# A change to a kernel

A Trainium2 kernel in Tile for eight cores. Each change is traced through the code before it is run; then its result is given, and at the end why.

## The inputs

From the reference program:

~~~python
D_MODEL = 1024
BATCH = 1
SEQ = 256
DEPTH = 2
CTX_LEN = 256
GRID_W = 64
EPS = 1e-6
CONV_W = D_MODEL // 4
CONV_K = 31
MLSTM_DH = 64
MLSTM_W = D_MODEL // 4
MLSTM_HEADS = MLSTM_W // MLSTM_DH
MLSTM_CHUNK = 64
DIFF_DH = 64
DIFF_DV = 2 * DIFF_DH
DIFF_W = D_MODEL // 2
DIFF_HEADS = DIFF_W // DIFF_DV
MIX_W = CONV_W + MLSTM_W + DIFF_W
Q_BLOCK = 128
ROPE_BASE = 10000.0
AXIS_ROT = DIFF_DH // 2
IN_SIZES = (2 * CONV_W, MLSTM_W, MLSTM_W, MLSTM_W, MLSTM_W, 4 * MLSTM_HEADS, 2 * DIFF_HEADS * DIFF_DH, 2 * DIFF_HEADS * DIFF_DH, DIFF_W)
IN_W = sum(IN_SIZES)
PEER_HEADS = 8
PEER_DK = 128
N_KEYS = 128
N_EXPERTS = N_KEYS * N_KEYS
PEER_TOPK = 16
TOKEN_BLOCK = 128
kernel_name = "hybrid_conv_mlstm_diffattn_peer_block"
_drawn_inputs = setup_float32
def setup_float32(seed: int = 0) -> dict:
    key = jax.random.key(0)
    ks = jax.random.split(key, 24)
    f32 = jnp.float32
    def nrm(k, shape, scale):
        return jax.random.normal(k, shape, f32) * scale
    gate_offset = jnp.array([0.0, 3.0, 0.0, 3.0], f32)[None, :, None]
    return {
        "x": nrm(ks[0], (BATCH, SEQ, D_MODEL), 1.0),
        "c": nrm(ks[1], (BATCH, D_MODEL), 1.0),
        "ctx": nrm(ks[2], (BATCH, CTX_LEN, D_MODEL), 1.0),
        "c_ctx": nrm(ks[3], (D_MODEL,), 1.0),
        "ada_w": nrm(ks[4], (DEPTH, D_MODEL, 6 * D_MODEL), 0.5 * D_MODEL ** -0.5),
        "ada_b": nrm(ks[5], (DEPTH, 6 * D_MODEL), 0.02),
        "norm1_g": 1.0 + nrm(ks[6], (DEPTH, D_MODEL), 0.02),
        "norm2_g": 1.0 + nrm(ks[7], (DEPTH, D_MODEL), 0.02),
        "w_in": nrm(ks[8], (DEPTH, D_MODEL, IN_W), D_MODEL ** -0.5),
        "conv_w": nrm(ks[9], (DEPTH, CONV_K, 1, CONV_W), CONV_K ** -0.5),
        "conv_b": nrm(ks[10], (DEPTH, CONV_W), 0.02),
        "conv_ln_g": 1.0 + nrm(ks[11], (DEPTH, CONV_W), 0.02),
        "conv_ln_b": nrm(ks[12], (DEPTH, CONV_W), 0.02),
        "mlstm_gate_b": gate_offset + nrm(ks[13], (DEPTH, 4, MLSTM_HEADS), 0.5),
        "mlstm_norm_g": 1.0 + nrm(ks[14], (DEPTH, MLSTM_DH), 0.02),
        "diff_lambda": nrm(ks[15], (DEPTH, 4, DIFF_DH), 0.1),
        "diff_norm_g": 1.0 + nrm(ks[16], (DEPTH, DIFF_DV), 0.02),
        "w_out": nrm(ks[17], (DEPTH, MIX_W, D_MODEL), MIX_W ** -0.5),
        "peer_wq": nrm(ks[18], (DEPTH, D_MODEL, PEER_HEADS * PEER_DK), D_MODEL ** -0.5),
        "peer_keys": nrm(ks[19], (DEPTH, PEER_HEADS, 2, N_KEYS, PEER_DK // 2), (PEER_DK // 2) ** -0.5),
        "peer_u": nrm(ks[20], (DEPTH, N_EXPERTS, D_MODEL), D_MODEL ** -0.5),
        "peer_v": nrm(ks[21], (DEPTH, N_EXPERTS, D_MODEL), PEER_HEADS ** -0.5),
        "final_g": 1.0 + nrm(ks[22], (D_MODEL,), 0.02),
    }
def setup_float32(seed=0):
    import zlib
    import numpy as np
    out = dict(_drawn_inputs(seed))
    spreads = {}
    factors = {'norm1_g': 5.138,
     'norm2_g': 4.378,
     'conv_b': 7.519,
     'conv_ln_g': 8.0,
     'conv_ln_b': 8.0,
     'mlstm_norm_g': 8.0,
     'diff_lambda': 8.0,
     'diff_norm_g': 7.298,
     'final_g': 2.828}
    for name, (base, spread) in spreads.items():
        noise = np.random.default_rng([zlib.crc32(name.encode()), seed]).standard_normal(out[name].shape)
        drawn = base * np.exp(spread * noise) if base else spread * noise
        out[name] = jnp.asarray(drawn.astype(out[name].dtype))
    for name, factor in factors.items():
        out[name] = (out[name] * factor).astype(out[name].dtype)
    return out
def setup_inputs():
    return {k: jnp.asarray(v).astype(jnp.bfloat16) for k, v in setup_float32(0).items()}
~~~

## The kernel

This version passes the check below. Parts that the changes do not touch are left out, as marked.

~~~python
import math
import numpy as np
import ml_dtypes
from concourse import mybir
import concourse.bass as bass
from concourse.kernels.custom_comms.mesh import (
    tile_mesh_allgather_device,
    tile_mesh_alltoall_device,
)
A = mybir.AluOpType
AF = mybir.ActivationFunctionType
AX = mybir.AxisListType
f32 = mybir.dt.float32
bf = mybir.dt.bfloat16
# ... lines 15 to 83 left out
def bc(ap, shape):
    return ap.to_broadcast(shape)
# ... lines 86 to 88 left out
def _kernel(tc, ins, outs):
    nc = tc.nc
    V, S, T, G = nc.vector, nc.scalar, nc.tensor, nc.gpsimd
# ... lines 92 to 94 left out
    with tc.sbuf_pool(name="cp", bufs=1) as C, tc.sbuf_pool(name="wp", bufs=1) as W, \
# ... lines 96 to 99 left out
        def pu(dt=f32, w=512):
            return PS.tile([128, w], dt, name="pu", tag="pu", bufs=2)
# ... lines 102 to 142 left out
        ident = C.tile([128, 128], bf, name="ident")
        nc.scalar.dma_start(out=ident[:], in_=con["id"][:, :])
# ... lines 145 to 159 left out
        rows = C.tile([98, 128], bf, name="rows")
        G.memset(rows[:], 0.0)
# ... lines 162 to 173 left out
        def addrows(key, ap2d, eng=G):
            n = ap2d.shape[0]
            eng.dma_start(out=rows[pos[0]:pos[0] + n, :], in_=ap2d)
# ... lines 177 to 188 left out
        G.dma_start(out=rows[64:66, 0:32], in_=ins["conv_b"][:, :])
        RO["cb"] = 64
        G.dma_start(out=rows[96:98, 0:64], in_=ins["mlstm_norm_g"][:, :])
# ... lines 192 to 222 left out
        def make_wif(l):
            tg = fh()
            tv = tg[:, 0:256].rearrange("p (k q c) -> p k q c", q=2, c=16)
            for q in range(2):
                G.tensor_tensor(tv[:, :, q], wins[l][:, :, 544:560],
                                bc(fl[:, 6 + 16 * q:22 + 16 * q].unsqueeze(1), [128, 8, 16]), A.mult)
            ws = sm(16)
            V.tensor_reduce(ws[:].rearrange("p (k q) -> p k q", q=2), tv, AX.X, A.add)
            wif = wt([128, 8, 128], bf, "wif", "wif")
            G.tensor_copy(wif[:].rearrange("p k (q c) -> p k q c", q=2),
                          bc(ws[:].rearrange("p (k q) -> p k q", q=2).unsqueeze(3), [128, 8, 2, 64]))
            wifs[l] = wif
# ... lines 235 to 237 left out
        code = pkt[:, 680:734].bitcast(i32)
# ... lines 239 to 308 left out
        def u_fill(l, n, engs="VS"):
            for _ in range(n):
                i = unext[l]
                if i >= 16:
                    return
                if UT[l] is None:
                    UT[l] = wt([128, 8, 2048], bf, "UT", "UT")
                u_load(l, i + 1)
                unext[l] += 1
                pt = pu(bf, 1024)
                for k in range(8):
                    T.transpose(pt[:, 128 * k:128 * k + 128], ust[l, i][:, 128 * k:128 * k + 128], ident[:])
                dst = UT[l][:, :, 128 * i:128 * i + 128]
                src = pt[:].rearrange("p (k j) -> p k j", k=8)
                if engs[i % len(engs)] == "V":
                    V.tensor_copy(dst, src)
                else:
                    S.activation(dst, src, AF.Copy)
                if i not in ublk:
                    u_load(l, uld[l] + 1)
        cp_ = pu(bf, 1024)
        T.transpose(cp_[:, 0:16], crow[:], ident[0:16, 0:16])
# ... lines 331 to 336 left out
        V.reciprocal(sg[:], sg[:])
        V.tensor_tensor(sg[:], sg[:], cT[:], A.mult)
        s4 = C.tile([128, 4, 8], f16, name="s4")
        sgv = sg[:].rearrange("p (v k) -> p v k", v=2)
        V.tensor_copy(s4[:, 0:2, :], sgv)
        V.tensor_tensor(s4[:, 2:4, :], sgv, s4[:, 0:2, :], A.subtract)
        xT = C.tile([128, 2, 8, 32], f32, name="xT")
        xp = pu(bf, 1024)
        for k in range(8):
            T.transpose(xp[:, 64 * k:64 * k + 64], xin[:, 128 * k:128 * k + 128], ident[0:64, 0:64])
        V.tensor_copy(xT[:].rearrange("p h k u -> p k h u"), xp[:, 0:512].rearrange("p (k h u) -> p k h u", k=8, h=2))
        ion = C.tile([128, 128], i32, name="ion")
        G.iota(ion[:], pattern=[[1, 128]], base=0, channel_multiplier=0)
        ix = C.tile([128, 128, 8], f16, name="ix")
        G.tensor_copy(ix[:], bc(ion[:].unsqueeze(2), [128, 128, 8]))
        bd = C.tile([128, 128], bf, name="bd")
        G.memset(bd[:], 0.0)
        G.memset(bd[0:64, 0:64], 1.0)
        G.memset(bd[64:128, 64:128], 1.0)
        UB = C.tile([128, 2, 284], f16, name="UB")
        G.memset(UB[:], 0.0)
        w1 = C.tile([64, 512], f32, name="w1")
        G.memset(w1[32:64, :], 1.0)
        w2 = C.tile([64, 512], f32, name="w2")
        G.memset(w2[0:32, :], 1.0 / 32)
        vS = C.tile([128, 4, 65], f16, name="vS")
        G.memset(vS[:], 1.0)
        id16 = C.tile([128, 128], f16, name="id16")
        G.tensor_copy(id16[:], ident[:])
        vec = C.tile([128, 98], f32, name="vec")
        def vcol(key, l, n):
            return vec[:, RO[key] + l * n:RO[key] + (l + 1) * n]
        def rsq(out, in_, scale, n):
            t = sm(n)
            S.activation(t[:], in_, AF.Ln, scale=scale, bias=eps[:])
            S.activation(out, t[:], AF.Exp, scale=-0.5)
        def pstat(xv, nh, eng="S"):
            NT = 32 * nh
            sq = fr(bf, 1024)
            sqv = sq[:, 0:8 * NT].rearrange("p (h k u) -> p h k u", k=8, u=32)
            if eng == "S":
                S.activation(sqv, xv, AF.Square)
            else:
                V.tensor_tensor(sqv, xv, xv, A.mult)
            pss = pu()
            for k in range(8):
                T.matmul(pss[:, 0:NT].rearrange("p (h u) -> p h u", h=nh), lhsT=onesb[:], rhs=sqv[:, :, k, :],
                         start=(k == 0), stop=(k == 7))
            rs = sm(64)
            rsq(rs[:, 0:NT], pss[:, 0:NT], 1.0 / 1024, NT)
            return rs[:, 0:NT].rearrange("p (h u) -> p h u", h=nh)
        def rep_k(ap, nh):
            return [bc(ap[:, h, :].unsqueeze(1), [128, 8, 32]) for h in range(nh)]
        modS = {}
        modc = [C.tile([128, 6, 2], f32, name="mod%d" % l) for l in range(2)]
        def mod_mm(l):
            pm = pu()
            for ct in range(6):
                for k in range(8):
                    T.matmul(pm[:, 4 * ct:4 * ct + 4], lhsT=ada[l, k // 4][:, k % 4, 128 * ct:128 * ct + 128],
                             rhs=s4[:, :, k], start=(k == 0), stop=(k == 7))
            mod = modc[l]
            pv = pm[:, 0:24].rearrange("p (c v) -> p c v", v=4)
            V.tensor_tensor(mod[:], pv[:, :, 0:2], bc(abT[:, 6 * l:6 * l + 6].unsqueeze(2), [128, 6, 2]), A.add)
            V.tensor_tensor(mod[:], pv[:, :, 2:4], mod[:], A.add)
            gather([mod[:].rearrange("p c v -> p (c v)")])
        def warm(n):
            b = pu()
            for _ in range(n):
                T.matmul(b[:].rearrange("p (a b) -> p a b", b=8), lhsT=id16[:], rhs=ix[:, 0:64, :], start=True, stop=True)
        def mchunk(l, m):
            return modT[l][:, 8 * m:8 * m + 8, :].rearrange("p k v -> p v k")
        A1 = [None, None]
        A2 = [None, None]
        def make_A(l, which=(0, 1)):
            for q, (nm, lst, m) in enumerate((("n1", A1, 1), ("n2", A2, 4))):
                if q not in which:
                    continue
                t = C.tile([128, 2, 8], f32, name="A_%s%d" % (nm, l))
                V.scalar_tensor_tensor(t[:], mchunk(l, m), 1.0, bc(vcol(nm, l, 8).unsqueeze(1), [128, 2, 8]),
# ... lines 417 to 423 stand in the diff
            V.tensor_tensor(xnv[:, h], xT[:, h], rep_k(rs0, 2)[h], A.mult)
# ... lines 425 to 431 stand in the diff
        warm(8)
        hTt = {}
# ... lines 434 to 444 stand in the diff
            cw4 = sm(256, bf)
            pc = pu()
            for l in range(2):
                G.tensor_copy(cw4[0:32, 128 * l:128 * l + 128].rearrange("p (g c) -> p g c", g=4),
                              bc(cwr[:, l, :].unsqueeze(1), [32, 4, 32]))
                T.matmul(pc[:, 32 * l:32 * l + 32], lhsT=cw4[0:32, 128 * l:128 * l + 128], rhs=ident[0:32, 0:32],
                         start=True, stop=True)
            wsel = sm(16)
            for g in range(4):
                V.tensor_copy(wsel[32 * g:32 * g + 32, :].rearrange("p (l j) -> p l j", l=2),
                              pc[32 * g:32 * g + 32, 0:64].rearrange("p (l j g) -> p l j g", l=2, g=4)[:, :, :, g])
            for l in range(2):
                CW[l] = wt([128, 8, 128], bf, "CW", "CW%d" % l)
                V.tensor_tensor(CW[l][:], bc(em.unsqueeze(1), [128, 8, 128]),
                                bc(wsel[:, 8 * l:8 * l + 8].unsqueeze(2), [128, 8, 128]), A.mult)
        gsel = C.tile([128, 4, 16], f32, name="gsel")
        ifb = C.tile([128, 4], f32, name="ifb")
        nlam = C.tile([128, 2], f32, name="nlam")
        gd = C.tile([128, 2], f32, name="gd")
        def make_ifb():
            V.tensor_scalar(cbm[:], vec[:, RO["cb"]:RO["cb"] + 2], fl[:, 2:3], None, A.mult)
            for l in range(2):
                for q in range(2):
                    V.tensor_tensor(gsel[:, 2 * l + q, :], gb[:, 16 * l:16 * l + 16],
                                    fl[:, 6 + 16 * q:22 + 16 * q], A.mult)
            V.tensor_reduce(ifb[:], gsel[:], AX.X, A.add)
        def make_small():
            lpr = fh()
            dlv = dl[:].rearrange("p (a b d) -> p a b d", a=4, b=2)
            V.tensor_tensor(lpr[:].rearrange("p (a d) -> p a d", a=4), dlv[:, :, 0, :], dlv[:, :, 1, :], A.mult)
            lsum = sm(4)
            V.tensor_reduce(lsum[:], lpr[:].rearrange("p (a d) -> p a d", a=4), AX.X, A.add)
            lex = sm(4)
            S.activation(lex[:], lsum[:], AF.Exp)
            for l in range(2):
                li = 0.8 - 0.6 * math.exp(-0.3 * l)
                V.tensor_tensor(nlam[:, l:l + 1], lex[:, 2 * l + 1:2 * l + 2], lex[:, 2 * l:2 * l + 1], A.subtract)
                V.tensor_scalar(nlam[:, l:l + 1], nlam[:, l:l + 1], -li, None, A.add)
                V.tensor_scalar(gd[:, l:l + 1], vcol("dng", l, 1), 1.0 - li, None, A.mult)
        KT = [None, None]
        def make_keys(l):
            KT[l] = wt([128, 8, 128], bf, "KT", "KT")
            kp = pu(bf, 1024)
            for h in range(8):
                T.transpose(kp[:, 128 * h:128 * h + 128], keyr[l][:, h, :, :].rearrange("p a d -> p (a d)"), ident[:])
            S.activation(KT[l][:], kp[:].rearrange("p (h n) -> p h n", h=8), AF.Copy)
        def mod_hl(xnv, nh, h0, Am, shc, hi, lo):
            for h in range(nh):
                V.tensor_tensor(xnv[:, h], xnv[:, h], bc(Am[:, h0 + h].unsqueeze(2), [128, 8, 32]), A.mult)
                V.tensor_tensor(xnv[:, h], xnv[:, h], bc(shc[:, h0 + h].unsqueeze(2), [128, 8, 32]), A.add)
                S.activation(hi[:, h], xnv[:, h], AF.Copy)
                V.tensor_tensor(lo[:, h], xnv[:, h], hi[:, h], A.subtract)
        def modnorm(xv, nh, h0, Am, shc, hi, lo):
            xa = fr()
            xav = xa[:, 0:256 * nh].rearrange("p (h k u) -> p h k u", k=8, u=32)
            sq = fr(bf, 1024)
            sqv = sq[:, 0:256 * nh].rearrange("p (h k u) -> p h k u", k=8, u=32)
            S.activation(sqv, xv, AF.Square)
            for h in range(nh):
                V.tensor_tensor(xav[:, h], xv[:, h], bc(Am[:, h0 + h].unsqueeze(2), [128, 8, 32]), A.mult)
            pss = pu()
            NT = 32 * nh
            for k in range(8):
                T.matmul(pss[:, 0:NT].rearrange("p (h u) -> p h u", h=nh), lhsT=onesb[:], rhs=sqv[:, :, k, :],
                         start=(k == 0), stop=(k == 7))
            rs = sm(64)
            rsq(rs[:, 0:NT], pss[:, 0:NT], 1.0 / 1024, NT)
            rv = rs[:, 0:NT].rearrange("p (h u) -> p h u", h=nh)
            for h in range(nh):
                V.tensor_tensor(xav[:, h], xav[:, h], bc(rv[:, h].unsqueeze(1), [128, 8, 32]), A.mult)
                V.tensor_tensor(xav[:, h], xav[:, h], bc(shc[:, h0 + h].unsqueeze(2), [128, 8, 32]), A.add)
                S.activation(hi[:, h], xav[:, h], AF.Copy)
            for h in range(nh):
                V.tensor_tensor(lo[:, h], xav[:, h], hi[:, h], A.subtract)
        hs0 = wt([128, 2, 2, 8, 32], f16, "hs", "GS", 2)
        make_A(0, (0,))
        mod_hl(xnv, 2, 0, A1[0], mchunk(0, 0), hs0[:, 0], hs0[:, 1])
        gather([hs0[:, a, hf].rearrange("p k u -> p (k u)") for hf in range(2) for a in range(2)])
        win_rest(after(hs0[0:1, 1, 1, 7, 31:32]))
        ld(out=dl[:], in_=ins["diff_lambda"][:, :, :].rearrange("l g h -> (l g h)").partition_broadcast(128))
# ... lines 525 to 546 left out
        def snd_begin(s):
            if s.l not in srt:
                srt[s.l] = wt([128, 4, 8, 4, 32], f16, "sr", "GS", 2)
            s.snd, s.rcv = srt[s.l][:, 2 * s.hf], srt[s.l][:, 2 * s.hf + 1]
            begin([s.rcv.rearrange("p r a t -> p r (a t)")])
# ... lines 552 to 560 left out
        def p_qk(s):
            s.pQK = ps()[:, 0:256]
            proj(s, s.pQK, lambda k: s.w[:, k, 0:128], [0, 1], True, True)
# ... lines 564 to 592 left out
        def m_rope(s):
            pSw = pu()
# ... lines 595 to 604 left out
        def m_scan(s):
# ... lines 606 to 612 left out
            on = bc(one1[0:64, :], [64, 256])
            ze = bc(zer1[0:64, :], [64, 256])
# ... lines 615 to 625 left out
        def m_scan2(s):
            c0 = s.c0
            Bn, c_, nf, nb, ze, init, keep = s.scan
            V.tensor_tensor_scan(nf, c_, ze, init(2), A.max, A.max)
            V.tensor_tensor_scan(nb[:, ::-1], c_[:, ::-1], ze, init(3), A.max, A.max)
            keep(2, nf[:, 255:256])
            keep(3, nb[:, 0:1])
            if s.q:
                nfs = fh()
                S.mul(nfs[32:64, :], nf[32:64, :], fl[32:64, 4:5])
                V.scalar_tensor_tensor(w2[32:64, c0:c0 + 256], nb[32:64, :], fl[32:64, 5:6], nfs[32:64, :], A.mult, A.add)
                s.mt = fh()
                V.scalar_tensor_tensor(s.mt[32:64, :], w2[32:64, c0:c0 + 256], -32.0, Bn[32:64, :], A.mult, A.add)
# ... lines 639 to 687 left out
                else:
                    V.tensor_copy(dst, u16[0:32, 0:256])
        def m_emt(s):
            pm4 = pu()
            for i in range(2):
                T.matmul(pm4[:, i:i + 1], lhsT=s.mt[32:33, 128 * i:128 * i + 128], rhs=one1[32:33, :],
                         start=True, stop=True)
            s.emt = sm(4)
            S.activation(s.emt[:, 0:2], pm4[:, 0:2], AF.Exp, scale=-1.0)
        def m_weight(s, j0):
            if j0 == 0:
                s.mP = wt([128, 4 if s.hf else 2, 256], f16, "mP", "mP%d" % s.hf)
            pD, pSm = ps(), ps()
            inseg = s.hf == 0 or j0 == 2
            t = slice(s.c0, s.c0 + 256)
            for z in range(2):
                j = j0 + z
                o = pD[:, 256 * z:256 * z + 256]
                T.matmul(o, lhsT=w1[:, 128 * j:128 * j + 128], rhs=w2[:, t], start=True, stop=not inseg)
                if inseg:
                    T.matmul(o, lhsT=ident[:], rhs=mkt[:, z, :], start=False, stop=True)
                T.matmul(pSm[:, 256 * z:256 * z + 256], lhsT=mkT[:, 128 * j:128 * j + 128], rhs=s.mqT, start=True, stop=True)
            dj = fr()
            S.activation(dj[:], pD[:], AF.Exp)
            V.tensor_tensor(s.mP[:, j0:j0 + 2, :].rearrange("p j t -> p (j t)"), pSm[:], dj[:], A.mult)
        def m_trans(s):
            s.PT = wt([128, 2 * (s.hf + 1), 256], f16, "PT", "PT%d" % s.hf)
            for i in range(2):
                pt = pu(f16, 1024)
                for kt in range(s.nk // 128):
                    T.transpose(pt[:, 128 * kt:128 * kt + 128], s.pr[i][:, 128 * kt:128 * kt + 128], id16[:])
                src = pt[:, 0:s.nk].rearrange("p (k q) -> p k q", q=128)
                dst = s.PT[:, :, 128 * i:128 * i + 128]
                if i % 2 == 0:
                    V.tensor_copy(dst, src)
                else:
                    S.activation(dst, src, AF.Copy)
        def slot(s, j):
            return s.snd[:, :, j, :]
        def pview(ap):
            return ap.rearrange("p (s u) -> p s u", s=8)
        def m_conv(s):
            s.pCO = ps()
            for j in range(8):
                T.matmul(s.pCO[:, 0:256], lhsT=CW[s.l][:, j, :], rhs=UB[:, s.hf, 4 * j:4 * j + 256],
                         start=(j == 0), stop=(j == 7))
            S.activation(slot(s, 1), pview(s.pCO[:, 0:256]), AF.Identity, bias=cbm[:, s.l:s.l + 1])
            pOg = pu()
            T.matmul(pOg[:, 0:256], lhsT=em[64:96, :], rhs=s.oS[64:96, :], start=True, stop=True)
            S.activation(slot(s, 2), pview(pOg[:, 0:256]), AF.Copy)
        def m_out(s):
            pN = ps()
            n = 2 * (s.hf + 1)
            for i in range(2):
                for j in range(n):
                    T.matmul(pN[:, 65 * i:65 * i + 65], lhsT=s.mP[:, j, 128 * i:128 * i + 128], rhs=vS[:, j, :],
                             start=(j == 0), stop=(j == n - 1))
            pO = s.pCO[:, 256:512]
            for kt in range(n):
                T.matmul(pO, lhsT=vd[:, kt, :], rhs=s.PT[:, kt, :], start=(kt == 0), stop=(kt == n - 1))
            pNv = pN[:, 0:130].rearrange("p (i c) -> p i c", c=65)
            den = sm(4)
            S.activation(den[:, 0:2], pNv[:, :, 64], AF.Abs)
            V.tensor_tensor(den[:, 0:2], den[:, 0:2], s.emt[:, 0:2], A.max)
            V.reciprocal(den[:, 0:2], den[:, 0:2])
            h2m = fh(f16, 512)
            h2v = h2m[:, 0:256].rearrange("p (i g e) -> p i g e", g=2, e=64)
            for g in range(2):
                V.tensor_tensor(h2v[:, :, g, :], pNv[:, :, 0:64], bc(den[:, 0:2].unsqueeze(2), [128, 2, 64]), A.mult)
            S.activation(slot(s, 3), pview(pO), AF.Copy)
            s.h2v = h2v
        def m_out2(s):
            h2v = s.h2v
            ph = pu(f16, 1024)
            for i in range(2):
                T.transpose(ph[:, 128 * i:128 * i + 128], h2v[:, i, :, :].rearrange("p g e -> p (g e)"), id16[:])
            V.tensor_scalar(slot(s, 0), pview(ph[:, 0:256]), fl[:, 3:4], None, A.mult)
            a2a(s.snd.rearrange("p s a t -> p s (a t)"))
        NT = 32
        def t_stat(s):
# ... lines 768 to 776 stand in the diff
            rv = s.rcv.rearrange("p (h s) a t -> p h s a t", s=2)
            V.scalar_tensor_tensor(odv, rv[:, :, 1, 3, :], nlam[:, l:l + 1], rv[:, :, 0, 3, :], A.mult, A.add)
            sq = fh(bf, 512)
            s.sq2 = sq2 = fh()
            V.tensor_tensor(sq[:, 2 * NT:6 * NT], od[:, 0:4 * NT], od[:, 0:4 * NT], A.mult)
            S.activation(sq2[:, 0:2 * NT].rearrange("p (q t) -> p q t", q=2), s.yc, AF.Square)
            S.activation(sq[:, 0:2 * NT].rearrange("p (q t) -> p q t", q=2), s.hsm, AF.Square)
            V.tensor_copy(sq2[:, 2 * NT:4 * NT].rearrange("p (q t) -> p q t", q=2), s.yc)
            s.pst = pst = ps()
            T.matmul(pst[:, 2 * NT:6 * NT], lhsT=onesb[:], rhs=sq[:, 2 * NT:6 * NT], start=True, stop=True)
            for q in range(2):
                T.matmul(pst[:, 6 * NT:7 * NT], lhsT=ones[:], rhs=sq2[:, (2 + q) * NT:(3 + q) * NT],
                         start=(q == 0), stop=(q == 1))
            for q in range(2):
                T.matmul(pst[:, 7 * NT:8 * NT], lhsT=ones[:], rhs=sq2[:, q * NT:(q + 1) * NT],
                         start=(q == 0), stop=(q == 1))
            T.matmul(pst[:, 0:2 * NT], lhsT=bd[:], rhs=sq[:, 0:2 * NT], start=True, stop=True)
        def t_mix(s):
            l, pst, od, sq2 = s.l, s.pst, s.od, s.sq2
            rs = fh()
            mu = sm(32)
            mu2 = sm(32)
            s.mix = mix = wt([128, 8, NT], f16, "mix", "mix", 2)
            ez = fh()
            S.activation(ez[:, 2 * NT:4 * NT].rearrange("p (q t) -> p q t", q=2), s.og, AF.Exp, scale=-1.0)
            S.activation(rs[:, 2 * NT:6 * NT], pst[:, 2 * NT:6 * NT], AF.Ln, scale=1.0 / 128, bias=eps[:])
            S.activation(rs[:, 2 * NT:6 * NT], rs[:, 2 * NT:6 * NT], AF.Exp, scale=-0.5)
            V.tensor_scalar(mu[:], pst[:, 6 * NT:7 * NT], 1.0 / 256, None, A.mult)
            V.tensor_tensor(mu2[:], mu[:], mu[:], A.mult)
            V.scalar_tensor_tensor(mu2[:], pst[:, 7 * NT:8 * NT], 1.0 / 256, mu2[:], A.mult, A.subtract)
            V.tensor_scalar(mu2[:], mu2[:], 0.0, None, A.max)
            S.activation(rs[:, 6 * NT:7 * NT], mu2[:], AF.Ln, bias=eps[:])
            S.activation(rs[:, 6 * NT:7 * NT], rs[:, 6 * NT:7 * NT], AF.Exp, scale=-0.5)
            S.activation(rs[:, 0:2 * NT], pst[:, 0:2 * NT], AF.Ln, scale=1.0 / 64, bias=eps[:])
            S.activation(rs[:, 0:2 * NT], rs[:, 0:2 * NT], AF.Exp, scale=-0.5)
            z = fh()
            zv = z[:, 0:2 * NT].rearrange("p (q t) -> p q t", q=2)
            ycs = sq2[:, 2 * NT:4 * NT].rearrange("p (q t) -> p q t", q=2)
            V.tensor_tensor(zv, ycs, bc(mu[:].unsqueeze(1), [128, 2, NT]), A.subtract)
            V.scalar_tensor_tensor(mix[:, 4:8, :].rearrange("p h t -> p (h t)"), od[:, 0:4 * NT], gd[:, l:l + 1],
                                   rs[:, 2 * NT:6 * NT], A.mult, A.mult)
            V.tensor_tensor(zv, zv, bc(rs[:, 6 * NT:7 * NT].unsqueeze(1), [128, 2, NT]), A.mult)
            for q in range(2):
                V.tensor_scalar(zv[:, q, :], zv[:, q, :], vcol("clg", l, 2)[:, q:q + 1], vcol("clb", l, 2)[:, q:q + 1],
                                A.mult, A.add)
            S.activation(ez[:, 0:2 * NT], z[:, 0:2 * NT], AF.Exp, scale=-1.0)
            S.activation(ez[:, 0:4 * NT], ez[:, 0:4 * NT], AF.Ln, bias=one1[:])
            S.activation(ez[:, 0:4 * NT], ez[:, 0:4 * NT], AF.Exp, scale=-1.0)
            hr = fh()
            hrv = hr[:, 0:2 * NT].rearrange("p (q t) -> p q t", q=2)
            V.tensor_tensor(hrv, s.hsm, rs[:, 0:2 * NT].rearrange("p (q t) -> p q t", q=2), A.mult)
            V.scalar_tensor_tensor(mix[:, 2:4, :].rearrange("p q t -> p (q t)"), hr[:, 0:2 * NT], vcol("mng", l, 1),
                                   ez[:, 2 * NT:4 * NT], A.mult, A.mult)
            V.tensor_tensor(mix[:, 0:2, :], zv, ez[:, 0:2 * NT].rearrange("p (q t) -> p q t", q=2), A.mult)
        def resid(s, pd, m, n0=0, n1=8):
            l, h = s.l, s.hf
            tmp = fh()
            tv = tmp[:, 0:32 * (n1 - n0)].rearrange("p (k u) -> p k u", u=32)
            V.tensor_tensor(tv, pd, bc(mchunk(l, m)[:, h, n0:n1].unsqueeze(2), [128, n1 - n0, 32]), A.mult)
            V.tensor_tensor(xT[:, h, n0:n1], xT[:, h, n0:n1], tv, A.add)
        def t_out(s):
            l, mix = s.l, s.mix
            py = ps()
            for ks in ((4, 5, 6, 7), (2, 3), (0, 1)):
                for d in range(8):
                    for k in ks:
                        T.matmul(py[:, NT * d:NT * d + NT], lhsT=wo[l][k // 4][:, k % 4, 128 * d:128 * d + 128], rhs=mix[:, k, :],
                                 start=(k == 4 and d == 0), stop=(k == 1 and d == 7))
            resid(s, py[:, 0:256].rearrange("p (k u) -> p k u", k=8), 2)
            _tap("xm%d%d" % (l, s.hf), xT[:, s.hf])
        def h2_begin(s):
            if s.l == 0:
                if 0 not in h2Tt:
                    h2Tt[0] = wt([128, 2, 8, 8, 32], f16, "h2T", "X3")[:]
                s.h2T = h2Tt[0][:, s.hf]
            else:
                s.h2T = slot9([128, 8, 8, 32], f16, "h2T", "W0")
            begin([s.h2T.rearrange("p r k u -> p r (k u)")])
        def h2_send(s):
            s.h2 = wt([128, 2, 1, 8, 32], f16, "h2", "h2", 2)
# ... lines 857 to 866 left out
        def H(s, n, eng="S"):
            for _ in range(n):
# ... lines 869 to 872 left out
                while unext[s.l] <= i:
                    u_fill(s.l, 1, "VS")
# ... lines 875 to 926 left out
        def e_top(s):
# ... lines 928 to 931 left out
            for z in range(2):
                en = fh()
                V.scalar_tensor_tensor(en[:].bitcast(i32).rearrange("p (r n) -> p r n", n=128),
                                       psc[z][:, 0:128 * HG].bitcast(i32).rearrange("p (r n) -> p r n", n=128), -128,
                                       bc(ion[:].unsqueeze(1), [128, HG, 128]), A.bitwise_and, A.bitwise_or)
# ... lines 937 to 942 left out
            for a in range(2):
                S.activation(itx[a][:].rearrange("p (j h k) -> p j h k", h=HG, k=16),
                             bc(itv[:, :, a, :].rearrange("p h j -> p j h").unsqueeze(3), [128, 16, HG, 16]), AF.Copy)
        def e_cand(s):
# ... lines 947 to 950 left out
            for a0, na, nbb in CAND:
                o = cv[:, :, c0_:c0_ + na * nbb].rearrange("p h (a b) -> p h a b", b=nbb)
                V.tensor_tensor(o, bc(stv[:, :, 0, a0:a0 + na].unsqueeze(3), [128, HG, na, nbb]),
                                bc(stv[:, :, 1, 0:nbb].unsqueeze(2), [128, HG, na, nbb]), A.add)
                c0_ += na * nbb
            V.scalar_tensor_tensor(cv.bitcast(i32), cv.bitcast(i32), -256,
                                   bc(code.unsqueeze(1), [128, HG, NCAND]), A.bitwise_and, A.bitwise_or)
# ... lines 958 to 963 left out
            V.tensor_tensor(gxv, bv, bc(bv[:, :, 0:1], [128, HG, 16]), A.subtract)
# ... lines 965 to 973 left out
            V.tensor_tensor(X3[:, 2, :].rearrange("p (h k) -> p h k", k=16), gxv,
                            bc(gs[:, 0:HG].unsqueeze(2), [128, HG, 16]), A.mult)
            for a in range(2):
                eq = fh(f16, 512)
                e3 = eq[:].rearrange("p (j m z) -> p j m z", j=16, z=8)
                V.tensor_tensor(e3, bc(abf[:, HK * a:HK * a + HK].rearrange("p (m z) -> p m z", z=8).unsqueeze(1), [128, 16, HK // 8, 8]),
                                bc(ix[:, 0:16, :].unsqueeze(2), [128, 16, HK // 8, 8]), A.is_equal)
# ... lines 981 to 986 left out
        def e_sel(s):
            _tap("X3%d%d" % (s.l, s.hf), s.X3[:])
            pid3 = pu()
            for q in range(3):
                for g in range(NG):
                    T.matmul(pid3[HK * g:HK * g + HK, NT * q:NT * q + NT], lhsT=s.X3[:, q, :],
                             rhs=id16[:, NT * g:NT * g + NT], start=True, stop=True)
            s.K3 = M.tile([128, 3, NT], f16, name="K3", tag="K3", bufs=2)
            V.tensor_copy(s.K3[:], pid3[:, 0:3 * NT].rearrange("p (q t) -> p q t", q=3))
        def wmul(s):
            for n0 in range(0, 16, 4):
                av = s.act[:, n0:n0 + 4, :].rearrange("p i (r u) -> p i r u", u=32)
                V.tensor_tensor(av, av, s.GR[:, :, n0:n0 + 4, :].rearrange("p r i u -> p i r u"), A.mult)
        def g_chunk(s, c4):
            if c4 == 0:
                s.GS = wt([128, 128, 32], f16, "GSt", "GS", 2)
            tb = 8 * c4
            Ae = fr(f16, 1024)
            Be = fr(f16, 1024)
            Av = Ae[:].rearrange("p (i t) -> p i t", t=8)
            Bv = Be[:].rearrange("p (i t) -> p i t", t=8)
            def kc(q):
                return bc(s.K3[:, q, tb:tb + 8].unsqueeze(1), [128, 128, 8])
            V.tensor_tensor(Av, kc(0), ix[:], A.is_equal)
            V.tensor_tensor(Bv, kc(1), ix[:], A.is_equal)
            V.tensor_tensor(Av, Av, kc(2), A.mult)
            s.AB = Av, Bv
        def g_mm(s, c4):
            Av, Bv = s.AB
            for b2 in range(2):
                pg = ps()
                for t in range(4):
                    T.matmul(pg[:, 128 * t:128 * t + 128], lhsT=Bv[:, :, 4 * b2 + t], rhs=Av[:, :, 4 * b2 + t],
                             start=True, stop=True)
                tt = 8 * c4 + 4 * b2
                S.activation(s.GS[:, :, tt:tt + 4].rearrange("p i t -> p t i"),
                             pg[:].rearrange("p (t i) -> p t i", t=4), AF.Copy)
        def g_send(s):
            a2a(s.GS[:].rearrange("p (s i) u -> p s (i u)", s=8))
        def pr_begin(q0, q1):
            PR = wt([128, 8, 2 * (q1 - q0), 32], f16, "PR", "GR", 2)
            begin([PR[:].rearrange("p r d t -> p r (d t)")])
            return PR
        def out_piece(s, qs, fill=()):
            nd = 2 * len(qs)
            q0 = min(qs)
            PO = wt([128, 8, nd, 32], f16, "PO", "GS", 2)
            for q in qs:
                for d in range(2):
                    pd = ps()
                    for i in range(16):
                        T.matmul(pd[:, 0:256], lhsT=Vq[s.l, q][:, i, 128 * d:128 * d + 128],
                                 rhs=s.act[:, i, :], start=(i == 0), stop=(i == 15))
                    dst = PO[:, :, 2 * (q - q0) + d, :]
                    src = pd[:, 0:256].rearrange("p (s u) -> p s u", u=32)
                    if d % 2 == 0:
                        V.tensor_copy(dst, src)
                    else:
                        S.activation(dst, src, AF.Copy)
            a2a(PO[:].rearrange("p s d t -> p s (d t)"))
        def in_piece(s, PR, q0, q1):
            nd = 2 * (q1 - q0)
            pdl = ps()
            for r in range(8):
                T.matmul(pdl[:, 0:32 * nd], lhsT=id16[:], rhs=PR[:, r].rearrange("p d t -> p (d t)"),
                         start=(r == 0), stop=(r == 7))
            resid(s, pdl[:, 0:32 * nd].rearrange("p (k u) -> p k u", u=32), 5, 2 * q0, 2 * q1)
        def next_begin(hf):
            t = wt([128, 8, 2, 8, 32], f16, "hT", H_TAG[1][0] if hf == 0 else "X1")
            hTt[1, hf] = t
            begin([t[:, :, a].rearrange("p r k u -> p r (k u)") for a in range(2)])
        def next_h(hf):
            hs = wt([128, 2, 1, 8, 32], f16, "hs1", "h2", 2)
            modnorm(xT[:, hf:hf + 1], 1, hf, A1[1], mchunk(1, 0), hs[:, 0], hs[:, 1])
            gather([hs[:, a, 0].rearrange("p k u -> p (k u)") for a in range(2)])
        c, x = half(0, 0), half(0, 1)
        snd_begin(c)
        hv_begin(c)
        gate = after(c.hT[0:1, 7, 1, 7, 31:32])
        load_wo(0, gate)
        hv_begin(x)
        p_if(c)
        g_if(c)
        p_qk(c)
        p_m(c)
# ... lines 1072 to 1119 stand in the diff
        h2_begin(c)
        t_out(c)
        make_keys(0)
        h2_send(c)
        t_stat(x)
        gate = after(c.h2T[0:1, 7, 7, 31:32])
        load_ada(1, 0, gate)
        load_ada(1, 1)
        load_v(0, 2)
        load_v(0, 3)
        h2_begin(x)
        e_q(c)
        t_mix(x)
        e_begin(c)
        e_begin(x)
        H(c, 2)
        e_scores(c)
        t_out(x)
        H(c, 2)
        h2_send(x)
        e_top(c)
        H(c, 4)
        mod_begin(1)
        H(c, 2)
        e_q(x)
        e_scores(x)
        mod_mm(1)
        make_A(1)
        gate = after(x.h2T[0:1, 7, 7, 31:32])
        load_v(0, 0, gate)
        load_v(0, 1)
        load_win(1)()
        load_keys(1)
        gr_begin(c)
        H(c, 4)
        e_cand(c)
        H(c, 2)
        e_sel(c)
        x.raw = True
        for c4 in range(4):
            g_chunk(c, c4)
            H(x, 1)
            g_mm(c, c4)
        e_top(x)
        e_cand(x)
        g_send(c)
        H(x, 3)
        gelu(c, 8)
        gelu(x, 16)
        gr_begin(x)
        H(x, 4)
        e_sel(x)
        for c4 in range(4):
            g_chunk(x, c4)
            H(x, 2)
            g_mm(x, c4)
        wmul(c)
        g_send(x)
        H(x, 16)
        S.preload_act_table_set("natural_log_exp_and_others")
        PRc = pr_begin(0, 4)
        u_load(1, 3)
        make_wif(1)
        out_piece(c, (2, 3, 0, 1))
        wmul(x)
        PRx = pr_begin(2, 4)
        out_piece(x, (2, 3))
        in_piece(c, PRc, 0, 4)
        next_begin(0)
        next_h(0)
        PRy = pr_begin(0, 2)
        ublk.clear()
        u_fill(1, 2, "VS")
        out_piece(x, (0, 1))
        c1 = half(1, 0)
        hv_begin(c1)
        p_if(c1)
        p_qk(c1)
        p_m(c1)
        in_piece(x, PRx, 2, 4)
# ... lines 1200 to 1207 left out
        m_scan2(c1)
        m_val(c1)
        u_fill(1, 2, "VS")
# ... lines 1211 to 1220 left out
        p_qk(x)
# ... lines 1222 to 1226 left out
        m_scan2(x)
# ... lines 1228 to 1232 left out
        u_fill(1, 3, "VS")
        m_emt(x)
        m_weight(x, 0)
        m_softn(x)
        m_weight(x, 2)
# ... lines 1238 to 1243 left out
        u_fill(1, 3, "VS")
        t_stat(x)
        u_fill(1, 2, "VS")
        t_mix(x)
# ... lines 1248 to 1250 left out
        u_fill(1, 3, "VS")
# ... lines 1252 to 1287 left out
        V.tensor_tensor(xov, xv, bc(rs[:, 0].unsqueeze(1), [128, 8, 32]), A.mult)
        ob = fh(bf, 512)
        obv = ob[:, 0:256].rearrange("p (k t) -> p k t", k=8)
        V.tensor_tensor(obv, xov, bc(vcol("fg", 0, 8).unsqueeze(2), [128, 8, 32]), A.mult)
        pf = ps(bf, 1024)
        for k in range(8):
            T.transpose(pf[0:32, 128 * k:128 * k + 128], obv[:, k, :], ident[:])
# ... lines 1295 to 1298 left out
~~~

## The check

Each version is built for the chip and then run in the instruction-level simulator with its race detector on. The run must end, and the outputs must be finite and agree with the reference within bounds. A version can fail by a data race, a semaphore race, a deadlock, NaN or inf, wrong values, a read of memory that it has not written, or a refusal by the build. The simulator fills memory that was never written with NaN and refuses most reads of bytes that still belong to an earlier tile. Tile gives a tile its slot at its first write; tiles of one tag take their slots in the order in which the code first writes them, while other ready work may be reordered; a deadlock over slots is found when the kernel is built. The race detector takes semaphore waits and drains, with what follows from them, as order. Queue order serves between TensorE's matmuls and transposes, except in the row-tile case below; on another engine it does not order a compute instruction's write after an earlier compute instruction's read, whatever the distance. It also counts as data races, when nothing orders them, two engines on one PSUM bank and 32-partition quadrant, reads included; two matmuls from different row tiles of one tiling mode into one bank and quadrant; and two Pool instructions in which different Q7 cores both read or both write the same 16 partitions, the cores being counted from each operand's start partition. A wait on an engine's compute instruction covers its earlier compute instructions. Most reads of SBUF or PSUM bytes last written under another tensor's name are refused, padding included.

## Change 1, to the kernel above

~~~diff
--- before.py
+++ after.py
@@ -417,7 +417,6 @@
                                        A.add, A.mult)
                 lst[l] = t
         rs0 = pstat(xT[:], 2, "V")
-        make_wif(0)
         xn = fr()
         xnv = xn[:].rearrange("p (h k u) -> p h k u", k=8, u=32)
         for h in range(2):
@@ -425,7 +424,13 @@
         ap_ = pu(bf, 1024)
         T.transpose(ap_[:, 0:12], abr[:], ident[0:12, 0:12])
         V.tensor_copy(abT[:], ap_[:, 0:12])
+        V.tensor_copy(rows[64:66, 32:128].rearrange("p (g c) -> p g c", g=3), bc(rows[64:66, 0:32].unsqueeze(1), [2, 3, 32]))
+        V.tensor_copy(rows[96:98, 64:128], rows[96:98, 0:64])
+        vp = pu(bf, 1024)
+        T.transpose(vp[:, 0:98], rows[:], ident[0:98, 0:98])
+        V.tensor_copy(vec[:], vp[:, 0:98])
         mod_mm(0)
+        make_wif(0)
         gate = after(modc[0][0:1, 0, 0:1])
         gate(pkt[0:1, 0:1])
         ld(out=pkt[:], in_=con["pk"][bass.ds(pid, 1), :, :].rearrange("o p k -> (o p) k"))
@@ -434,11 +439,6 @@
         for hf in range(2):
             hTt[0, hf] = wt([128, 8, 2, 8, 32], f16, "hT", H_TAG[0][hf])
         begin([hTt[0, hf][:, :, a].rearrange("p r k u -> p r (k u)") for hf in range(2) for a in range(2)])
-        V.tensor_copy(rows[64:66, 32:128].rearrange("p (g c) -> p g c", g=3), bc(rows[64:66, 0:32].unsqueeze(1), [2, 3, 32]))
-        V.tensor_copy(rows[96:98, 64:128], rows[96:98, 0:64])
-        vp = pu(bf, 1024)
-        T.transpose(vp[:, 0:98], rows[:], ident[0:98, 0:98])
-        V.tensor_copy(vec[:], vp[:, 0:98])
         CW = [None, None]
         cbm = C.tile([128, 2], f32, name="cbm")
         def make_conv():
@@ -768,9 +768,9 @@
             l = s.l
             s.p1 = p1 = ps()
             p1v = p1[:, 0:6 * NT].rearrange("p (q a t) -> p q a t", q=2, a=3)
-            for q in range(2):
-                for rr in range(4):
-                    T.matmul(p1v[:, q], lhsT=id16[:], rhs=s.rcv[:, 4 * q + rr, 0:3, :], start=(rr == 0), stop=(rr == 3))
+            rq = s.rcv.rearrange("p (q r) a t -> p q r a t", q=2)
+            for rr in range(4):
+                T.matmul(p1v, lhsT=id16[:], rhs=rq[:, :, rr, 0:3, :], start=(rr == 0), stop=(rr == 3))
             s.hsm, s.yc, s.og = p1v[:, :, 0, :], p1v[:, :, 1, :], p1v[:, :, 2, :]
             s.od = od = fh()
             odv = od[:, 0:4 * NT].rearrange("p (h t) -> p h t", h=4)
@@ -1072,48 +1072,48 @@
         g_qk(c)
         m_scan(c)
         m_copy(c)
+        m_scan2(c)
         m_scores(c)
         m_conv_in(c)
         p_if(x)
-        m_scan2(c)
         m_soft(c)
         m_val(c)
         g_if(x)
         m_softn(c)
+        p_qk(x)
         m_emt(c)
         m_weight(c, 0)
         m_trans(c)
         m_conv(c)
-        p_qk(x)
         m_out(c)
         p_m(x)
         g_qk(x)
         m_out2(c)
         m_rope(x)
         m_scan(x)
+        m_scan2(x)
+        make_small()
         m_copy(x)
         m_val(x)
         m_scores(x)
         m_conv_in(x)
-        m_scan2(x)
+        m_emt(x)
+        m_weight(x, 0)
         m_soft(x)
-        u_fill(0, 2, "VS")
+        u_fill(0, 1, "VS")
         snd_begin(x)
         gate = after(c.rcv[0:1, 7, 3, 31:32])
         load_wq(0, gate)
         load_keys(0)
-        make_small()
-        m_emt(x)
+        m_weight(x, 2)
         m_softn(x)
-        m_weight(x, 0)
         t_stat(c)
-        m_weight(x, 2)
         m_trans(x)
-        t_mix(c)
         m_conv(x)
         m_out(x)
         u_fill(0, 1, "VS")
         m_out2(x)
+        t_mix(c)
         gate = after(x.rcv[0:1, 7, 3, 31:32])
         u_load4(0, "X4", gate)
         u_load4(0, "X5")
~~~

### Trace

1. Hunks in order.
   - (a) `make_wif(0)` moves from after `pstat` to after `mod_mm(0)`. It touches tags behind `fh`, `sm` and "wif", all on Pool and VectorE.
   - (b) The fill of `rows`, the transpose into `vp` (tag "pu") and the copy to `vec` move from after the `begin` of `hTt` to before `mod_mm(0)`.
   - (c) `t_stat` replaces two four-matmul groups by one group over `p1v`.
   - (d) The layer-0 schedule moves `m_scan2`, `p_qk(x)`, `make_small`, `m_emt(x)`, `m_weight(x, 0)`, `m_weight(x, 2)` and `t_mix(c)`, and one `u_fill(0, 2)` becomes `u_fill(0, 1)`.

2. Hunk (a): does `make_wif(0)` now read something overwritten? It reads `wins[0]` and `fl`. The nearby writer is `ld(out=pkt[:], ...)`, and the block still stands above it, so its side of that load is unchanged whether or not `fl` lies in `pkt`. Its Pool operands are SBUF tiles. Its product `wif` serves projections called much later. The Pool work now follows the gather in `mod_mm(0)`; nothing printed makes the gather depend on `wif`.

3. Hunk (b): are all 98 rows written before the transpose? `G.memset(rows[:], 0.0)` covers the tile, and the loads `rows[64:66, 0:32]` and `rows[96:98, 0:64]` stand far above. Between the old and new places the diff shows only `mod_mm`, `pkt`, `hTt` and `begin`; none writes `rows`. The copies start at partitions 64 and 96 and read the same partitions. `vp` is 1024 bf16, 2048 bytes, one bank.
   "pu" has two slots: `ap_` and `vp` take them, then `pm` takes the one freed by the copy to `abT`. Each copy depends only on its transpose and on loads, so no slot circle forms. The first printed read of `vec` afterwards is in `make_A(0, (0,))`, below.

4. Hunk (c): does one group give the same sums? `rq` splits r as (q r), q=2, so element [q, rr] is 4q+rr.
   - For rr=0 the rhs takes ranks 0 and 4, for rr=1 ranks 1 and 5, for rr=3 ranks 3 and 7. These are the old indices.
   - Source shape [128, 2, 3, 32] equals that of `p1v`; a and t run contiguously for 96 elements and q steps 512.
   - The output is 192 fp32 columns, 768 bytes of one bank. The Trainium skill's PSUM page says a first matmul clears the bits of the whole bank and overwrites its own outputs. Here that is rr=0 over all 192 columns; rr=1 to 3 find the bits set and add.
   The old second start cleared bits under a finished group; the new form has a single start, so nothing is lost.

5. Hunk (d), `m_scan2`. For c: `s.scan` comes from `m_scan(c)`, still above. `m_scan2(c)` writes `w2[32:64, c0:c0+256]` and `s.mt`, which `m_weight(c, 0)` and `m_emt(c)` read later. For x: the carries kept by `keep(2, ...)` in c precede x's `init(2)`. `m_scan2(x)` still follows `m_weight(c, 0)`.
   Does it need `m_copy(x)`, now below it? Its printed inputs are `Bn, c_, nf, nb, ze`, the carries behind `init`, and `fl`. Lines 639 to 687, which may hold its tail, are left out. Scan temporaries are released earlier, while `s.mt` lives longer, so `fh` pressure does not plainly rise.

6. `p_qk(x)` early: `pQK` holds one `ps` slot across `m_weight(c, 0)`, whose `pD` and `pSm` free themselves through `dj` and `mP`. At `m_out(c)` the held set includes pQK, pCO, pN, as in the old order.

7. `make_small` now runs before `m_copy(x)`. `dl` is loaded far above, `vec` is ready, and `nlam` is written before `t_stat(c)`.

8. `m_weight(x, 0)` before `m_soft(x)`: it reads `mkT` and `s.mqT`, after `m_copy(x)`, and `w1`, `w2` after `m_scan2(x)`. Its two banks may coexist with score banks; both pairs have consumers needing no further `ps` tile in what is printed. `m_emt(x)` gives `s.emt` before `m_out(x)`.

9. `t_mix(c)` after `m_out2(x)`: `p1` and `pst` stay held beside `pCO` and `pN`, four slots, with `m_weight(x, 2)` needing two in passing. The size of `ps` is left out. `t_mix` writes no PSUM and needs only `t_stat`, so its reads can be scheduled to release the banks. `od` and `sq2` are likewise held past `h2m`. `mix` is written before `t_out(c)`.

10. One fewer `u_fill`: could a block of `UT` stay unwritten? `H` runs `while unext[s.l] <= i: u_fill(s.l, 1, "VS")` before using block i, which closes it for `UT`. How `u_load4` numbers its blocks is left out. The exchange order, `m_out2(c)`, `snd_begin(x)`, `m_out2(x)`, is kept.

11. Nothing printed leads to a failure. The riskiest access is the merged group in `t_stat`, closed by `start=(rr == 0)` over the full `p1v`. The remaining doubt is a slot deadlock from the longer hold of `p1` and `pst`, with a smaller one over `u_load4`. The forecast is a pass.

Verdict before the run: it passes the check (chance of passing: 82 in 100).

### Result

The version passed the check.

## Why change 1 passed

A near version read memory that it had not written, or went out of bounds:

~~~text
concourse.bass_interp.WorkerFailure: Worker process crashed during simulation: 3 (exit code 1), 5 (exit code 1), 6 (exit code 1), 7 (exit code 1), 8 (exit code 1)
Worker 3 raised RuntimeError: Attempt to read data for sbuf tensor nlam_317 (id: 53) accessed memory that's uninitialized
(The other workers' errors are in this exception's `raised`, and on stderr.)
~~~

From that version to this one:

~~~diff
--- before.py
+++ after.py
@@ -1093,4 +1093,5 @@
         m_scan(x)
         m_scan2(x)
+        make_small()
         m_copy(x)
         m_val(x)
@@ -1111,5 +1112,4 @@
         m_conv(x)
         m_out(x)
-        make_small()
         u_fill(0, 1, "VS")
         m_out2(x)
~~~

`t_stat(c)` is where the near version broke. It computes `V.scalar_tensor_tensor(odv, rv[:, :, 1, 3, :], nlam[:, l:l + 1], ...)`, and among the printed lines only `make_small` writes `nlam`.

In the near version `make_small()` stood after `m_out(x)`. That is later in the code than `t_stat(c)`, which comes before `m_trans(x)`. A dependency tracked from code order cannot make a read wait for a write issued after it, so the read found bytes of `nlam` that nothing had written. The message agrees: worker 3 reports a read of `sbuf tensor nlam_317` that is "uninitialized". Other workers also crashed, but their errors are not printed.

This version puts `make_small()` right after `m_scan2(x)`, ahead of `t_stat(c)`. The write to `nlam` comes first and the read then waits for it. `gd`, written by the same helper, is likewise ready before `t_mix(c)`. The kernel before the change was protected in the same way, because its `make_small()` stood after `load_keys(0)`, still before `t_stat(c)`.

The code order decides the case, and the message confirms it. How the near version would behave on a chip is not run.

The trace in hindsight. The forecast was right. Step 7 decided it: "`nlam` is written before `t_stat(c)`" is the order whose loss broke the near version. Step 11 nevertheless ranked the merged group as the riskiest access.

Step 9 is false in "with `m_weight(x, 2)` needing two in passing" beside `p1` and `pst`. In the new order `m_weight(x, 2)` comes before `t_stat(c)`, so those two tiles do not exist yet; `p1`, `pst`, `pCO` and `pN` are the four held. The same step is too narrow in saying that `t_mix` "needs only `t_stat`": it also reads `gd`, which `make_small` writes, and `vec`.

Step 3 is false in "the diff shows only `mod_mm`, `pkt`, `hTt` and `begin`". `make_wif(0)` and the `gate` lines also stand there, though neither names `rows`.

Steps 5, 9 and 10 rested partly on left-out lines: the rest of the scan code, the size of `ps`, and `u_load4` with the index in `H`. The pass settles the slot doubt for the build, and that no unwritten block of `UT` was read in this run.

To carry over. When a setup helper such as `make_small()` is moved in a Tile schedule, find the first call in code order that reads each tile it writes, looking inside the called functions, and check that the helper still stands before it.
